# A change to a kernel

A Trainium2 kernel in raw Bass. Each change is traced through the code before it is run; then its result is given, and at the end why.

## The inputs

From the reference program:

~~~python
D_MODEL = 1024
BATCH = 1
SEQ = 512
DEPTH = 1
DEC_BATCH = 8
DEC_SEQ = 4
PAST_LEN = 4096
PAGE_SIZE = 128
MLA_HEADS = 8
QK_NOPE = 64
QK_ROPE = 32
V_HEAD = 64
Q_LORA = 256
KV_LORA = 128
FOX_HEADS = 8
FOX_HEAD_DIM = 64
FOX_W = FOX_HEADS * FOX_HEAD_DIM
MIX_WIDTH = MLA_HEADS * V_HEAD + FOX_W
IN_SIZES = (Q_LORA, KV_LORA, QK_ROPE, FOX_W, FOX_W, FOX_W, FOX_HEADS)
N_IN = sum(IN_SIZES)
IN_SPLITS = tuple(int(v) for v in np.cumsum(IN_SIZES)[:-1])
N_GROUPS = 4
EXPERTS_PER_GROUP = 8
TOP_K = 2
D_EXPERT = 256
Q_BLOCK = 128
ROPE_THETA = 10000.0
EPS = 1e-6
NEG = -1e30
MLA_SCALE = (QK_NOPE + QK_ROPE) ** -0.5
FOX_SCALE = FOX_HEAD_DIM ** -0.5
kernel_name = "hymba_mla_fox_hier_moe_step"
~~~

The reference program's inputs, by name, type and shape:

~~~text
x_prompt: float32 [1, 512, 1024]
x_sample: float32 [8, 4, 1024]
cache_mla_latent: float32 [320, 1, 128, 128]
cache_mla_krope: float32 [320, 1, 128, 32]
cache_fox_k: float32 [320, 1, 128, 8, 64]
cache_fox_v: float32 [320, 1, 128, 8, 64]
cache_fox_logf: float32 [320, 1, 128, 8]
page_table: int32 [8, 32]
c_prompt: float32 [1, 1024]
c_sample: float32 [8, 1024]
w_ada: float32 [1, 1024, 6144]
b_ada: float32 [1, 6144]
g_pre_mix: float32 [1, 1024]
g_post_mix: float32 [1, 1024]
g_pre_ffn: float32 [1, 1024]
g_post_ffn: float32 [1, 1024]
w_in: float32 [1, 1024, 1960]
b_forget: float32 [1, 8]
g_q_lora: float32 [1, 256]
g_kv_lora: float32 [1, 128]
w_uq: float32 [1, 256, 8, 96]
w_uk: float32 [1, 8, 128, 64]
w_uv: float32 [1, 8, 128, 64]
w_o: float32 [1, 1024, 1024]
w_group_router: float32 [1, 1024, 4]
b_group_router: float32 [1, 4]
w_expert_router: float32 [1, 1024, 4, 8]
b_expert_router: float32 [1, 4, 8]
w_gate: float32 [1, 4, 8, 1024, 256]
w_up: float32 [1, 4, 8, 1024, 256]
w_down: float32 [1, 4, 8, 256, 1024]
~~~

## The kernel

This version passes the check below. Parts that the changes do not touch are left out, as marked.

~~~python
from contextlib import ExitStack
import numpy as np
import concourse.bass as bass
from concourse import mybir
F32 = mybir.dt.float32
I32 = mybir.dt.int32
U32 = mybir.dt.uint32
ALU = mybir.AluOpType
ACT = mybir.ActivationFunctionType
AX = mybir.AxisListType
P = 128
D = 1024
KD = D // P
SEQ, NB, NS = 512, 8, 4
RS = NB * NS
PT = SEQ // P
NT = PT + 1
TOK = SEQ + RS
H = 8
QL, KL, R, NOPE, VH, FD = 256, 128, 32, 64, 64, 64
FW = H * FD
PAST, PAGE = 4096, 128
NJ = PAST // P
CJ = 4
NC = NJ // CJ
# ... lines 26 to 35 stand in the diff
FOX_SCALE = FD ** -0.5
HQ = H * NS
CIN = QL + KL + R + H
def side_by_side(tab):
    at, where, parts = 0, {}, []
    for name, a in tab.items():
        where[name] = (at, a.shape[1])
        at += a.shape[1]
        parts.append(a.astype(np.float32))
    return np.concatenate(parts, axis=1), where
def constants():
    p = np.arange(P)
    tab = {}
# ... lines 49 to 59 left out
    half = R // 2
# ... lines 61 to 75 left out
    m[:HQ] = np.tile(np.where(np.arange(NS)[None, :] <= (np.arange(HQ) % NS)[:, None], 0.0, NEG), (1, 2))
    tab["mask_new"] = m
    m = np.zeros((P, P))
    m[0] = 1
    tab["sel_prompt"] = m
    m = np.zeros((P, RS))
    m[1:1 + NB] = np.arange(NB)[:, None] == r[None, :] // NS
    tab["sel_sample"] = m
    tab["quarter"] = (p % QPP)[:, None]
    tab["first8"] = np.tile(8.0 - np.arange(8), (P, 1))
    return side_by_side(tab)
# ... lines 87 to 99 stand in the diff
        self.at = {n: i for i, n in enumerate(names)}
        self.per = [(len(names) + 1) // 2, len(names) // 2]
    def bank(self, name):
        return self.at[name] % 2
    def before(self, name, b):
        i = self.at[name]
        return b * self.per[i % 2] + i // 2
LOOP_UNITS = ([("k", j) for j in range(CJ)] + ["lf"] + [("k", j) for j in range(CJ, NJ)]
              + [("kr", 0)] + [("lat", c) for c in range(3)] + ["qr", ("lat", 3), "fqk", ("kr", 1), ("lat", 4), "cv"]
# ... lines 109 to 115 stand in the diff
        used = [0]
        def region(n):
            used[0] += n
            return ctx.enter_context(nc.sbuf_tensor(f"region{used[0]}", [P, n], F32))
        def sb(n, at=None):
            r, off = at or (region(n), 0)
            return r[:, off:off + n]
        def plus(at, n):
            return at[0], at[1] + n
        def split(v, **k):
            (key, n), = k.items()
            return v.rearrange(f"p (a {key}) -> p a {key}", **k)
        s = {}
        def sem(name):
            if name not in s:
                s[name] = ctx.enter_context(nc.semaphore(name))
            return s[name]
        def bank(i, n=512):
            return ps[:, 512 * i:512 * i + n]
        ctab = sb(cst.shape[1])
        C = {k: ctab[:, at:at + n] for k, (at, n) in where.items()}
# ... lines 137 to 139 left out
        HT0 = (region(KD * TOK), 0)
# ... lines 141 to 143 left out
        ZF0 = (region(NT * 3 * FW), 0)
# ... lines 145 to 149 left out
        krT4 = sb(SEQ)
# ... lines 151 to 167 left out
        SCR = (region(52900 - used[0]), 0)
# ... lines 169 to 226 left out
        wo = split(sb(KD * D, SCR), b=D)
        gb = sb(D, plus(SCR, 8192))
        gbs = sb(D, plus(SCR, 9216))
        yt = [sb(D, plus(SCR, 10240)), sb(D, plus(SCR, 11264))]
        xn2 = [sb(D, plus(SCR, 12288)), sb(D, plus(SCR, 13312))]
        wr = split(sb(KD * 36, plus(SCR, 14336)), b=36)
        rt0 = plus(SCR, 14336 + 288)
        lg = split(sb(NT * 36, rt0), b=36)
        rtmp = [sb(NT * 8, plus(rt0, 340 + 40 * i)) for i in range(8)]
        EW = plus(SCR, 15400)
# ... lines 237 to 267 stand in the diff
        def zdst(i, t):
            r = rows[t]
            return zc[0:r, t, :] if i == 0 else zf[0:r, t, (i - 1) * 512:i * 512]
        @block.sync
        def _(sp):
            sp.dma_start(ctab, cst).then_inc(sem("const_in"), 16)
            sp.dma_start(c9[0:1, :], a["c_prompt"]).then_inc(sem("c_in"), 16)
            sp.dma_start(c9[1:1 + NB, :], a["c_sample"]).then_inc(sem("c_in"), 16)
            w_ada = a["w_ada"][0].rearrange("(k p) n -> p k n", p=P)
            for n in range(12):
# ... lines 278 to 280 left out
                if n == 0:
                    sp.dma_start(b9[0:9, :], a["b_ada"].broadcast_to([9, 6 * D])).then_inc(sem("g_in"), 16)
                    for i, nme in enumerate(names):
                        sp.dma_start(g9[0:9, i, :], a[nme].broadcast_to([9, D])).then_inc(sem("g_in"), 16)
                    for ap, nme in ((gq, "g_q_lora"), (gkv, "g_kv_lora"), (bfg, "b_forget"), (brt[:, 0:NG], "b_group_router")):
                        sp.dma_start(ap, a[nme].broadcast_to([P, ap.shape[1]])).then_inc(sem("vec_in"), 16)
                    sp.dma_start(brt[:, NG:36], a["b_expert_router"].rearrange("l g e -> l (g e)").broadcast_to([P, 32])).then_inc(sem("vec_in"), 16)
# ... lines 288 to 292 left out
            for i in range(4):
# ... lines 294 to 296 left out
                    sp.dma_start(ring[0][:, :, 0:head], w_in[:, :, 0:head]).then_inc(sem("ring0"), 16)
                    sp.dma_start(ring[0][:, :, head:CIN], w_in[:, :, head + 3 * FW:head + 3 * FW + H]).then_inc(sem("ring0"), 16)
# ... lines 299 to 304 stand in the diff
            sp.dma_start(wuv[:, :, :], a["w_uv"][0].rearrange("h c v -> c h v")).then_inc(sem("wu_in"), 16)
            sp.wait_ge(sem("z_d"), 10)
            sp.wait_ge(sem("z_a"), 10)
            for k, (nme, c0) in enumerate((("fk", FW), ("fv", 2 * FW))):
# ... lines 309 to 316 left out
            with sp.Fori(0, NB) as b:
                sp.wait_ge(sem("pv_done0"), b)
                sp.wait_ge(sem("pv_done1"), b)
                sp.dma_start(vnew[0:NS, :], o["s_fv"][bass.ds(b, 1), 0].rearrange("b s h d -> (b s) (h d)")).then_inc(sem("new_in"), 16)
# ... lines 321 to 331 stand in the diff
            sp.dma_start(x[:, 0:PT, :], a["x_prompt"][0].rearrange("(t p) n -> p t n", p=P)).then_inc(sem("rows_in"), 16)
            sp.wait_ge(sem("x_zeroed"), 2)
# ... lines 334 to 339 left out
            def load_expert(e, q, done):
                for src, dst in ((wg, wgu[q][:, :, 0:F]), (wu, wgu[q][:, :, F:2 * F]), (wd, wdn[q][:, :, :])):
# ... lines 342 to 351 stand in the diff
            with sp.Fori(1, EXP // 4) as i:
                for q in range(4):
# ... lines 354 to 372 stand in the diff
            sp.dma_start(o["y_prompt"][0].rearrange("(t p) n -> p t n", p=P), x[:, 0:PT, :]).then_inc(sem("y_out"), 16)
            sp.dma_start(o["y_sample"].rearrange("b s n -> (b s) n"), x[0:RS, PT, :]).then_inc(sem("y_out"), 16)
            sp.wait_ge(sem("y_out"), 32)
# ... lines 376 to 381 stand in the diff
                pool.dma_start(ptab[g:P - QPP + g + 1:QPP, :], a["page_table"].rearrange("b g -> g b"),
                               allow_slow_non_contiguous=True).then_inc(sem("pt_in"), 16)
# ... lines 384 to 387 left out
            pool.tensor_scalar(basef, basef, float(QPP), C["quarter"], ALU.mult, ALU.add).then_inc(sem("idx"), 1)
            pool.wait_ge(sem("idx"), 2)
            q_idx = idx[:, 0:NB].bitcast(U32)
            pool.tensor_copy(q_idx, basef).then_inc(sem("idx"), 1)
            c_idx = idx[:, NB:NB * (NC + 1)].bitcast(U32)
            for c in range(NC):
                pool.tensor_scalar(c_idx[:, c * NB:(c + 1) * NB], basef, float(NC), float(c), ALU.mult, ALU.add).then_inc(sem("idx"), 1)
# ... lines 395 to 404 left out
            def gather(dst, rows_, index, done):
                pool.indirect_dma_start(out=dst, out_offset=None, in_=rows_,
                                        in_offset=bass.IndirectOffsetOnAxis(ap=index, axis=0)).then_inc(done, 16)
# ... lines 408 to 410 left out
            for b in range(NB):
# ... lines 412 to 414 left out
                gather(flat(lfb), lf_rows, q_idx[:, b:b + 1], sem("lf_in"))
                for n in range(2 * NC):
                    if n == 4:
                        if b:
                            pool.wait_ge(sem("pv_done1"), b)
                        gather(flat(lat), lat_rows, q_idx[:, b:b + 1], sem("lat_in"))
                        gather(krb, kr_rows, q_idx[:, b:b + 1], sem("lat_in"))
                    m = 2 * NC * b + n - 4
                    if m >= 0:
                        mb, mn_ = m // (2 * NC), m % (2 * NC)
                        if mn_ < NC:
                            last = ("k", mn_ * CJ + CJ - 1)
                            pool.wait_ge(sem(f"t_ready{U.bank(last)}"), U.before(last, mb) + 1)
# ... lines 428 to 430 left out
                    gather(flat(slot[n % 4]), fk_rows if n < NC else fv_rows,
                           c_idx[:, c * NB + b:c * NB + b + 1], sem(f"slot{n % 4}"))
            pool.wait_ge(sem("mixT_d"), PT)
# ... lines 434 to 480 stand in the diff
            act.activation(cs9[0:9, :], c9[0:9, :], ACT.Silu).then_inc(sem("cs"), 1)
            def norm_stats(v):
                for t in range(NT):
                    if t:
                        act.wait_ge(sem("sq"), NT * v + t)
                    act.activation(ps[:, 0:D], x[:, t, :], ACT.Square, accum_out=st[:, t:t + 1]).then_inc(sem("sq"), 1)
# ... lines 487 to 494 left out
            def hbank(t):
                return ps[:, 2048 + (t % 2) * 1024:2048 + (t % 2) * 1024 + 1024]
# ... lines 497 to 500 left out
            for n in range(0, 20, 2):
# ... lines 502 to 506 left out
                act.activation(d, bank(n % 4)[0:rows[t], 0:d.shape[1]], ACT.Copy).then_inc(sem("z_a"), 1)
# ... lines 508 to 522 left out
            with act.Fori(0, NB) as b:
# ... lines 524 to 564 left out
                for j in range(0, NJ, 2):
# ... lines 566 to 569 left out
                    if j == 12:
                        act.activation(fqk_h[:, :, 0:FD], zf[:, 0:PT, bass.ds(b * FD, FD)], ACT.Copy, scale=FOX_SCALE).then_inc(sem("p_staged"), 1)
                        act.activation(fqk_h[:, :, FD:2 * FD], zf[:, 0:PT, bass.ds(b * FD + FW, FD)], ACT.Copy).then_inc(sem("p_staged"), 1)
                    if j == 16:
                        act.activation(qr_h[:, :, :], qr[:, 0:PT, bass.ds(b * R, R)], ACT.Copy).then_inc(sem("p_staged"), 1)
# ... lines 575 to 577 left out
                act.activation(fqTa[0:FD, :], tb[0:FD, :], ACT.Copy).then_inc(sem("fq"), 1)
                act.activation(fkTa[0:FD, :], tb[FD:2 * FD, :], ACT.Copy).then_inc(*took("fqk"))
                lat_copy(4)
                tb = take("cv")
                act.activation(cv[:, :, :], split(tb[:, 0:PT * VH], b=VH), ACT.Copy).then_inc(*took("cv"))
# ... lines 583 to 602 left out
            for t in range(PT):
                act.wait_ge(sem("mixT_ps"), 2 * t + 1)
                act.activation(hT[:, 0:4, t * P:(t + 1) * P], split(bank(2 * (t % 2)), b=P), ACT.Copy).then_inc(sem("mixT_a"), 1)
            for t in range(NT):
# ... lines 607 to 610 left out
                act.activation(yt[1][0:r, :], ps[0:r, (t % 2) * 1024:(t % 2) * 1024 + 1024], ACT.Square,
# ... lines 612 to 615 left out
            act.wait_ge(sem("mixed"), NT)
            norm_stats(1)
# ... lines 618 to 663 stand in the diff
                act.wait_ge(sem("ysum"), t + 1)
                act.activation(pair[t % 2][0][0:r, :], ysum[t % 2][0:r, :], ACT.Square, accum_out=st[0:r, 30 + t:31 + t]).then_inc(sem("row_sq"), 1)
# ... lines 666 to 668 left out
        def _(pe):
            def mm(out, l, r, start=True, stop=True):
                return pe.matmul(out, l, r, start=start, stop=stop, skip_group_check=True)
            def tr(out, in_):
                return pe.transpose(out, in_, ident[0:in_.shape[0], 0:in_.shape[0]])
# ... lines 674 to 692 left out
            def hbank(t):
                return ps[:, 2048 + (t % 2) * 1024:2048 + (t % 2) * 1024 + 1024]
# ... lines 695 to 1061 left out
            for t in range(NT):
                r = rows[t]
                if t >= 2:
                    pe.wait_ge(sem("h2_a"), t - 1)
                    pe.wait_ge(sem("h2_d"), t - 1)
# ... lines 1067 to 1069 left out
            pe.wait_ge(sem("routing"), 1)
            pe.wait_ge(sem("h2_a"), NT)
            pe.wait_ge(sem("h2_d"), NT)
            cnt_ps = split(bank(3)[:, 0:(NT + 1) * EXP], b=EXP)
            for t in range(NT + 1):
                for u in range(min(t + 1, NT)):
                    w = C["negtri"][:, 0:P] if u == t else C["negtri"][:, P:2 * P]
                    l = mm(cnt_ps[:, t, :], w, both[:, u, :], u == 0, u == min(t, NT - 1))
            l.then_inc(sem("cnt_ps"), 1)
            pe.wait_ge(sem("routing"), 2)
            tr(bank(2)[:, 0:P], over).then_inc(sem("over_ps"), 1)
            pe.wait_ge(sem("routing"), 3)
# ... lines 1082 to 1105 stand in the diff
                if not (isinstance(n, int) and n == 0):
                    pe.wait_ge(sem("h_taken"), n)
                rows_T(q % 2).then_inc(sem("h_ps"), 1)
            def step_down(n, q):
                pe.wait_ge(sem("a_taken"), n + 1)
                if not (isinstance(n, int) and n == 0):
                    pe.wait_ge(sem("y_taken"), n)
                down(q).then_inc(sem("down"), 1)
            def step(i, q, first=False, last=False):
# ... lines 1115 to 1126 stand in the diff
                step(0, q, first=q == 0)
            with pe.Fori(1, EXP // 4 - 1) as i:
                for q in range(4):
                    step(i, q)
            for q in range(4):
# ... lines 1132 to 1151 stand in the diff
            gate_rows(1)
        @block.vector
        def _(dve):
            link = [0]
            def then(ins):
                link[0] += 1
                ins.then_inc(sem("dve_chain"), 1)
                dve.wait_ge(sem("dve_chain"), link[0])
            tt, ts, cp, stt = dve.tensor_tensor, dve.tensor_scalar, dve.tensor_copy, dve.scalar_tensor_tensor
            dve.wait_ge(sem("csT_ps"), 1)
            cp(csT[:, :, :], split(bank(4, KD * 16), b=16)[:, :, 0:9]).then_inc(sem("csT"), 1)
            dve.wait_ge(sem("g_in"), 80)
            for n in range(12):
                dve.wait_ge(sem("ring_used"), n + 1)
                tt(mod[0:9, n * 512:(n + 1) * 512], bank(6 + n % 2)[0:9, :], b9[0:9, n * 512:(n + 1) * 512], ALU.add).then_inc(sem("mod_taken"), 1)
            dve.wait_ge(sem("mod_taken"), 12)
            for v in range(2):
                m = mod[0:9, (3 * v + 1) * D:(3 * v + 2) * D]
                stt(m, m, 1.0, g9[0:9, 2 * v, :], ALU.add, ALU.mult).then_inc(sem("mod_rows"), 1)
                tt(G[0:9, v * D:(v + 1) * D], mod[0:9, (3 * v + 2) * D:(3 * v + 3) * D], g9[0:9, 2 * v + 1, :], ALU.mult).then_inc(sem("G_rows"), 1)
# ... lines 1172 to 1174 left out
            def hbank(t):
                return ps[:, 2048 + (t % 2) * 1024:2048 + (t % 2) * 1024 + 1024]
            def norm_modulate(v, xb):
                dve.wait_ge(sem("sq"), NT * v + NT)
                ts(st[:, 0:NT], st[:, 0:NT], 1.0 / D, EPS, ALU.mult, ALU.add).then_inc(sem("ms"), 1)
# ... lines 1180 to 1183 left out
                for t in range(NT + 1):
                    if t < NT:
                        if t >= 2:
                            dve.wait_ge(sem("xn_used"), NT * v + t - 1)
                        ts(xb[t % 2], x[:, t, :], st[:, 5 + t:6 + t], None, ALU.mult).then_inc(sem("xn"), 1)
                    if t >= 1:
                        m = t - 1
                        dve.wait_ge(sem("xn_used"), NT * v + m + 1)
                        if m < PT:
                            for k in range(KD // 2, KD):
                                ts(hT[:, k, m * P:(m + 1) * P], hbank(m)[:, k * P:(k + 1) * P], modT[:, 16 * v + 8 + k, 0:1],
                                   modT[:, 16 * v + k, 0:1], ALU.mult, ALU.add).then_inc(sem(f"hT_d{v}"), 1)
# ... lines 1196 to 1235 left out
            for t in range(NT):
                then(stt(zc[:, t, 0:QL], zc[:, t, 0:QL], st[:, 10 + t:11 + t], gq, ALU.mult, ALU.mult))
                ins = stt(ckvn[:, t, :], zc[:, t, QL:QL + KL], st[:, 15 + t:16 + t], gkv, ALU.mult, ALU.mult)
# ... lines 1239 to 1306 left out
            with dve.Fori(0, NB) as b:
# ... lines 1308 to 1445 left out
                ts(Osb[:, 0:P], bank(6)[:, 0:P], rin[:, 0:1], None, ALU.mult).then_inc(sem("osb"), 1)
                ts(Osb[:, P:2 * P], bank(6)[:, P:2 * P], rin[:, 1:2], None, ALU.mult).then_inc(sem("osb"), 1)
                p_out(7)
                tb = take("of")
                for p in range(4):
                    for h2 in range(2):
                        at = HQ * p + (2 * p + h2) * NS
                        ins = cp(mixTs[64 * h2:64 * h2 + 64, p, bass.ds(b * NS, NS)], tb[64 * h2:64 * h2 + 64, at:at + NS])
                        if (p, h2) != (3, 1):
                            nxt(ins)
                ins.then_inc(*took("of"))
                tb = take("om")
                cp(olT[:, :, bass.ds(b * NS, NS)], split(tb[:, 0:HQ], b=NS)).then_inc(*took("om"))
# ... lines 1459 to 1463 left out
            cp(hT[:, 0:4, SEQ:TOK], split(bank(7)[:, 0:4 * RS], b=RS)).then_inc(sem("mixTs"), 1)
            cp(hT[:, 4:8, SEQ:TOK], mixTs[:, :, :]).then_inc(sem("mixTs"), 1)
# ... lines 1466 to 1468 left out
            def gates(v):
                dve.wait_ge(sem("gb_ps"), v + 1)
                cp(gb, ps[:, 2048:3072]).then_inc(sem("gb"), 1)
                cp(gbs[0:RS, :], ps[0:RS, 3072:4096]).then_inc(sem("gb"), 1)
# ... lines 1473 to 1475 left out
            for t in range(NT):
                r = rows[t]
                g = gb if t < PT else gbs
                dve.wait_ge(sem("row_sq"), t + 1)
                ts(st[0:r, 20 + t:21 + t], st[0:r, 20 + t:21 + t], 1.0 / D, EPS, ALU.mult, ALU.add).then_inc(sem("row_ms"), 1)
                dve.wait_ge(sem("row_rt"), t + 1)
                then(dve.reciprocal(st[0:r, 25 + t:26 + t], st[0:r, 20 + t:21 + t]))
                then(stt(yt[0][0:r, :], ps[0:r, (t % 2) * 1024:(t % 2) * 1024 + 1024], st[0:r, 25 + t:26 + t], g[0:r, :], ALU.mult, ALU.mult))
                tt(x[0:r, t, :], x[0:r, t, :], yt[0][0:r, :], ALU.add).then_inc(sem("x1_done"), 1)
            dve.wait_ge(sem("x1_done"), NT)
# ... lines 1486 to 1494 stand in the diff
            then(cp(lg[0:RS, PT, :], bank(1)[0:RS, PT * 36:NT * 36]))
            then(tt(lg[:, :, :], lg[:, :, :], brt.unsqueeze(1).broadcast_to([P, NT, 36]), ALU.add))
            v5 = rtmp[0][:, 0:NT]
            ge = split(rtmp[1][:, 0:NT * NG], b=NG)
            then(dve.tensor_reduce(v5, lg[:, :, 0:NG], AX.X, ALU.max))
            tt(ge, lg[:, :, 0:NG], v5.unsqueeze(2).broadcast_to([P, NT, NG]), ALU.subtract).then_inc(sem("router_d"), 1)
            dve.wait_ge(sem("router_a"), 1)
            gw = rtmp[0][:, 5:10]
            then(dve.tensor_reduce(v5, ge, AX.X, ALU.add))
# ... lines 1504 to 1524 left out
            tt(es, es, v5.unsqueeze(2).broadcast_to([P, NT, NE]), ALU.subtract).then_inc(sem("router_d"), 1)
# ... lines 1526 to 1538 left out
            dve.wait_ge(sem("const2_in"), 16)
            for j, hot in enumerate((hot1, hot2)):
                c4 = pick[j].rearrange("p t (g e) -> p t g e", g=NG)
                for g in range(NG):
                    then(tt(c4[:, :, g, :], hot, hotg[:, :, g:g + 1].broadcast_to([P, NT, NE]), ALU.mult))
                then(dve.memset(pick[j][32:64, PT, :], 0.0))
                then(dve.memset(pick[j][64:128, PT, :], 0.0))
            tt(both[:, :, :], pick[0][:, :, :], pick[1][:, :, :], ALU.add).then_inc(sem("routing"), 1)
            dve.wait_ge(sem("cnt_ps"), 1)
# ... lines 1548 to 1618 stand in the diff
            for t in range(NT):
                r = rows[t]
                g = gb if t < PT else gbs
                dve.wait_ge(sem(f"pair_in{t % 2}"), 32 * (t // 2 + 1))
                if t >= 2:
                    dve.wait_ge(sem("y_done"), t - 1)
                then(ts(ysum[t % 2][0:r, :], pair[t % 2][0][0:r, :], wsel[0:r, 0, t:t + 1], None, ALU.mult))
                stt(ysum[t % 2][0:r, :], pair[t % 2][1][0:r, :], wsel[0:r, 1, t:t + 1], ysum[t % 2][0:r, :], ALU.mult, ALU.add).then_inc(sem("ysum"), 1)
                dve.wait_ge(sem("row_sq"), NT + t + 1)
                ts(st[0:r, 30 + t:31 + t], st[0:r, 30 + t:31 + t], 1.0 / D, EPS, ALU.mult, ALU.add).then_inc(sem("row_ms"), 1)
# ... lines 1629 to 1633 left out
                tt(x[0:r, t, :], x[0:r, t, :], yt[0][0:r, :], ALU.add).then_inc(sem("y_done"), 1)
# ... lines 1635 to 1645 left out
def kernel(**inputs):
    import numpy as _np
    import concourse.bacc as _bacc
    from concourse import mybir as _mybir
    from concourse.bass_utils import run_bass_kernel_spmd as _run
    nc = _bacc.Bacc("TRN2", target_bir_lowering=False, num_devices=1)
    arrays, ins, outs = {}, {}, {}
    for name in _INS:
        arr = _np.ascontiguousarray(inputs[name])
        arrays[f"in_{name}_dram"] = arr
        ins[name] = nc.dram_tensor(f"in_{name}_dram", arr.shape, _mybir.dt.from_np(arr.dtype), kind="ExternalInput").ap()
    table, where = constants()
    arrays["constants_dram"] = table
# ... lines 1659 to 1670 stand in the diff
~~~

## The check

Each version is built for the chip and then run in the instruction-level simulator with its race detector on. The run must end, and the outputs must be finite and agree with the reference within bounds. A version can fail by a data race, a semaphore race, a deadlock, NaN or inf, wrong values, a read of memory that it has not written, or a refusal by the build. The simulator fills memory that was never written with NaN and refuses most reads of bytes that still belong to an earlier tile.

## Change 1, to the kernel above

~~~diff
--- before.py
+++ after.py
@@ -26,10 +26,11 @@
 QPP = PAGE // NJ
 NG, NE, F = 4, 8, 256
 EXP = NG * NE
-CAP = P
-KB = -(-TOK // CAP)
-NCOL = EXP * KB
-OVER = 2 * TOK // CAP
+CAP = 64
+OB = 128
+KB = 1 - (CAP - TOK) // OB
+OVER = 2 * TOK // (CAP + 1)
+YROWS = EXP * CAP + OVER * OB
 EPS = 1e-6
 NEG = -1e30
 MLA_SCALE = (NOPE + R) ** -0.5
@@ -87,13 +88,9 @@
 def moe_constants():
     p = np.arange(P)
     tab = {}
-    tab["token"] = np.arange(NT)[None, :] * P + p[:, None]
     tab["first_row"] = np.tile(CAP * np.arange(EXP), (P, 1))
-    tab["first_block"] = np.tile(KB * np.arange(EXP), (P, 1))
-    k, e = 1 + p // EXP, p % EXP
-    tab["over_block"] = (KB * e + k)[:, None]
-    tab["over_expert"] = e[:, None]
-    tab["zeros"] = np.zeros((P, NCOL))
+    tab["over_expert"] = (p % EXP)[:, None]
+    tab["ranks"] = np.tile(OVER - np.arange(OVER), (P, 1))
     return side_by_side(tab)
 class Units:
     def __init__(self, names):
@@ -109,7 +106,7 @@
               + [("lat", c) for c in range(5, 8)] + [("pt", 0), ("pf", 0), ("pf", 1), ("po", 0), ("pt", 1), ("po", 1), ("pt", 2)]
               + [("po", 2), ("pt", 3), ("pm", 0), ("pm", 1), "pn"]
               + [(kind, i + (kind == "pt")) for i in range(3, 7) for kind in ("po", "pt")] + [("po", 7), "of", "om"])
-def layer(nc, a, o, cst, where, h2_rows, block_rows, y_rows, cst2, where2):
+def layer(nc, a, o, cst, where, hs_rows, y_rows, cst2, where2):
     U = Units(LOOP_UNITS)
     with ExitStack() as ctx:
         ps = ctx.enter_context(nc.psum_tensor("ps", [P, 4096], F32))
@@ -237,31 +234,30 @@
         wgu = [split(sb(KD * 2 * F, at), b=2 * F) for at in (ZF0, QA0, SCR, plus(SCR, 6144))]
         wdn = [split(sb(2 * D, at), b=D) for at in (plus(ZF0, 4096), EW, plus(SCR, 4096), plus(SCR, 10240))]
         hg = [sb(D, plus(EW, 2048)), sb(D, plus(EW, 3072))]
-        act_s, act_u = sb(F, plus(EW, 4096)), sb(F, plus(EW, 4352))
-        actT = split(sb(2 * P, plus(EW, 4608)), b=P)
-        hgT = split(sb(KD * P, HT0), b=P)
-        ysb = [sb(D, plus(HT0, D)), sb(D, plus(HT0, 2 * D))]
+        gu_s, act_s = sb(F, plus(EW, 4096)), split(sb(2 * CAP, plus(EW, 4352)), b=CAP)
+        actT = split(sb(2 * CAP, plus(EW, 4480)), b=CAP)
+        hgT = split(sb(KD * CAP, HT0), b=CAP)
+        ysb = [sb(512, plus(HT0, D)), sb(512, plus(HT0, D + 512))]
+        h2r = [sb(D, plus(ZF0, 6144)), hg[0], hg[1], xn2[0], xn2[1]]
+        zero = sb(512, plus(SCR, 20480))
         pair = [[sb(D, plus(ZF0, D * (2 * q + j))) for j in range(2)] for q in range(2)]
         ysum = [sb(D, plus(ZF0, 4 * D)), sb(D, plus(ZF0, 5 * D))]
         qflat = qr.rearrange("p t n -> p (t n)")
         pick = [split(qflat[:, 160 * j:160 * j + 160], b=EXP) for j in range(2)]
         both, place, yplace, scr32 = [split(qflat[:, 160 * j:160 * j + 160], b=EXP) for j in range(2, 6)]
-        tabf = qflat[:, 960:960 + NCOL]
-        tabi = qflat[:, 960 + NCOL:960 + 2 * NCOL].bitcast(U32)
         moe_tab = ncumT[:, 0:cst2.shape[1]]
         C2 = {k: moe_tab[:, at:at + n] for k, (at, n) in where2.items()}
-        placef = split(krT4[:, 0:4 * NT], b=NT)
-        placei = split(krT4[:, 20:20 + 4 * NT], b=NT).bitcast(U32)
+        placef = split(krT4[:, 0:2 * NT], b=NT)
+        placei = split(krT4[:, 20:20 + 2 * NT], b=NT).bitcast(U32)
         wsel = split(krT4[:, 40:40 + 2 * NT], b=NT)
         over = krT4[:, 64:64 + P]
-        overT, rank, osel = krT4[:, 304:304 + P], krT4[:, 193:194], krT4[:, 280:280 + 2 * OVER]
+        overT, rank, osel = krT4[:, 304:304 + P], krT4[:, 193:194], krT4[:, 280:280 + OVER]
         ybase = [krT4[:, 432 + EXP * q:432 + EXP * (q + 1)] for q in range(2)]
-        olistf = krT4[:, 204:204 + 2 * OVER + 1]
-        olisti = krT4[:, 224:224 + 2 * OVER + 1].bitcast(I32)
-        ocolf = krT4[:, 250:251]
-        ocoli = krT4[:, 251:252].bitcast(U32)
+        olistf = krT4[:, 204:204 + OVER + 1]
+        olisti = krT4[:, 224:224 + OVER + 1].bitcast(I32)
         KIND_F, KIND_M = 0, 1
-        y_blocks = y_rows.rearrange("(c p) n -> c p n", p=CAP)
+        h_blocks = hs_rows.rearrange("(c p) n -> c p n", p=CAP)
+        y_blocks = y_rows.rearrange("(c p) (h n) -> c h p n", p=CAP, h=2)
         block = ctx.enter_context(nc.Block())
         rows = [P] * PT + [RS]
         names = ["g_pre_mix", "g_post_mix", "g_pre_ffn", "g_post_ffn"]
@@ -299,6 +295,10 @@
                 else:
                     at = head + (i - 1) * FW
                     sp.dma_start(ring[n % 3][:, :, :], w_in[:, :, at:at + FW]).then_inc(sem(f"ring{n % 3}"), 16)
+            sp.wait_ge(sem("zeroed"), 1)
+            for q in range(8):
+                sp.dma_start(hs_rows.rearrange("(p c) (h n) -> p (c h) n", p=P, h=2)[:, 8 * q:8 * q + 8, :],
+                             zero.unsqueeze(1).broadcast_to([P, 8, 512])).then_inc(sem("hs_zero"), 16)
             sp.wait_ge(sem("modT"), 1)
             sp.dma_start(wuq[:, :, :], a["w_uq"][0].rearrange("(k p) h n -> p k (h n)", p=P)).then_inc(sem("wu_in"), 16)
             sp.dma_start(wuk[:, :, :], a["w_uk"][0].rearrange("h c n -> c h n")).then_inc(sem("wu_in"), 16)
@@ -321,11 +321,6 @@
                 sp.dma_start(cnew[0:NS, :], o["s_ckv"][bass.ds(b, 1), 0].rearrange("b s n -> (b s) n")).then_inc(sem("new_in"), 16)
             sp.wait_ge(sem("loop_done"), 3)
             sp.dma_start(moe_tab, cst2).then_inc(sem("const2_in"), 16)
-            for m in range(OVER):
-                sp.dma_start(y_blocks[EXP + m], ctab[:, 0:D]).then_inc(sem("c_in"), 16)
-            sp.wait_ge(sem("c_in"), 32 + 16 * OVER)
-            sp.wait_ge(sem("const2_in"), 16)
-            sp.dma_start(block_rows, C2["zeros"]).then_inc(sem("table_zero"), 16)
             sp.dma_start(wo[:, :, :], a["w_o"][0].rearrange("(k p) n -> p k n", p=P)).then_inc(sem("wo_in"), 16)
             sp.wait_ge(sem("mixT_a"), PT)
             sp.wait_ge(sem("mixT_d"), PT)
@@ -342,10 +337,6 @@
                     sp.dma_start(dst, src[bass.ds(e, 1)].rearrange("e p k f -> (e p) k f")).then_inc(done, 16)
             for q in range(2):
                 load_expert(q, q, sem(f"ew_in{q}"))
-            for t in range(NT):
-                sp.wait_ge(sem("h2_a"), t + 1)
-                sp.wait_ge(sem("h2_d"), t + 1)
-                sp.dma_start(h2_rows[t * P:t * P + rows[t], :], xn2[t % 2][0:rows[t], :]).then_inc(sem(f"h2_out{t % 2}"), 16)
             sp.wait_ge(sem("x1_done"), NT)
             for q in range(2, 4):
                 load_expert(q, q, sem(f"ew_in{q}"))
@@ -354,19 +345,20 @@
                     sp.wait_ge(sem("down"), 4 * i + q - 3)
                     load_expert(4 * i + q, q, sem(f"ew_in{q}"))
             sp.wait_ge(sem("olist"), 1)
-            flag = sp.value_load(olisti[0:1, 2 * OVER:2 * OVER + 1], min_val=0, max_val=OVER)
+            flag = sp.value_load(olisti[0:1, OVER:OVER + 1], min_val=0, max_val=OVER)
             with sp.If(flag > 0):
                 sp.wait_ge(sem("down"), EXP)
                 for m in range(OVER):
                     if m:
-                        sp.wait_ge(sem("down"), EXP + m)
-                    c = sp.value_load(olisti[0:1, m:m + 1], min_val=0, max_val=NCOL - 1)
-                    e = sp.value_load(olisti[0:1, OVER + m:OVER + m + 1], min_val=0, max_val=EXP - 1)
+                        sp.wait_ge(sem("down"), EXP + 2 * m)
+                    e = sp.value_load(olisti[0:1, m:m + 1], min_val=0, max_val=EXP - 1)
                     load_expert(e, 0, sem("ew_in0"))
-                    sp.dma_start(ocolf, block_rows[:, bass.ds(c, 1)], allow_slow_non_contiguous=True).then_inc(sem("ocol_in"), 16)
-                    sp.wait_ge(sem("y_taken"), EXP + 2 * m + 2)
-                    sp.dma_start(y_blocks[EXP + m], ysb[0]).then_inc(sem("y_out0"), 16)
-                    sp.wait_ge(sem("y_out0"), 8 * EXP + 16 * (m + 1))
+                    for half in range(2):
+                        n = 2 * m + half
+                        sp.wait_ge(sem("y_taken"), EXP + n + 1)
+                        for h in range(2):
+                            sp.dma_start(y_blocks[EXP + n, h], ysb[0][64 * h:64 * h + 64, :]).then_inc(sem("y_out0"), 16)
+                        sp.wait_ge(sem("y_out0"), 16 * EXP + 32 * (n + 1))
                 sp.drain()
             sp.nop().then_inc(sem("over_done"), 1)
             sp.wait_ge(sem("y_done"), NT)
@@ -376,6 +368,7 @@
         @block.gpsimd
         def _(pool):
             pool.memset(x[:, PT, :], 0.0).then_inc(sem("x_zeroed"), 1)
+            pool.memset(zero, 0.0).then_inc(sem("zeroed"), 1)
             ptab = idx[:, NB * (NC + 1):NB * (NC + 1) + NB].bitcast(I32)
             pool.wait_ge(sem("const_in"), 16)
             for g in range(QPP):
@@ -434,47 +427,40 @@
             pool.wait_ge(sem("mixT_a"), PT)
             pool.memset(x[:, PT, :], 0.0).then_inc(sem("x_zeroed"), 1)
             pool.wait_ge(sem("placed"), 1)
-            pool.wait_ge(sem("const2_in"), 16)
             pool.tensor_copy(placei[:, :, :], placef[:, :, :]).then_inc(sem("placei"), 1)
             pool.tensor_copy(olisti, olistf).then_inc(sem("olist"), 1)
             pool.wait_ge(sem("placei"), 1)
-            pool.wait_ge(sem("table_zero"), 16)
-            flat_table = block_rows.rearrange("p (n o) -> (p n) o", o=1)
+            pool.wait_ge(sem("hs_zero"), 128)
+            pool.wait_ge(sem("h2_a"), NT)
+            pool.wait_ge(sem("h2_d"), NT)
             for t in range(NT):
                 for j in range(2):
-                    pool.indirect_dma_start(out=flat_table, in_=C2["token"][0:rows[t], t:t + 1], in_offset=None,
+                    pool.indirect_dma_start(out=hs_rows, in_=h2r[t][0:rows[t], :], in_offset=None,
                                             out_offset=bass.IndirectOffsetOnAxis(ap=placei[0:rows[t], j, t:t + 1], axis=0)
                                             ).then_inc(sem("scattered"), 16)
             pool.wait_ge(sem("scattered"), 32 * NT)
-            pool.dma_start(tabf, block_rows).then_inc(sem("table_in"), 16)
-            pool.wait_ge(sem("table_in"), 16)
-            pool.tensor_copy(tabi, tabf).then_inc(sem("placei"), 1)
-            pool.wait_ge(sem("placei"), 2)
-            pool.wait_ge(sem("h2_out0"), 48)
-            pool.wait_ge(sem("h2_out1"), 32)
             for n in range(EXP):
                 if n >= 2:
                     pool.wait_ge(sem("h_ps"), n - 1)
-                gather(hg[n % 2], h2_rows, tabi[:, KB * n:KB * n + 1], sem(f"hg_in{n % 2}"))
+                pool.dma_start(hg[n % 2][0:CAP, :], h_blocks[n]).then_inc(sem(f"hg_in{n % 2}"), 16)
             pool.wait_ge(sem("olist"), 1)
-            flag = pool.value_load(olisti[0:1, 2 * OVER:2 * OVER + 1], min_val=0, max_val=OVER)
+            flag = pool.value_load(olisti[0:1, OVER:OVER + 1], min_val=0, max_val=OVER)
             with pool.If(flag > 0):
                 pool.wait_ge(sem("h_ps"), EXP)
-                for m in range(OVER):
-                    pool.wait_ge(sem("ocol_in"), 16 * (m + 1))
-                    pool.tensor_copy(ocoli, ocolf).then_inc(sem("ocoli"), 1)
-                    pool.wait_ge(sem("ocoli"), m + 1)
-                    gather(hg[0], h2_rows, ocoli, sem("hg_in0"))
-                    pool.wait_ge(sem("hg_in0"), 8 * EXP + 16 * (m + 1))
+                for n in range(2 * OVER):
+                    if n:
+                        pool.wait_ge(sem("h_ps"), EXP + n)
+                    pool.dma_start(hg[0][0:CAP, :], h_blocks[EXP + n]).then_inc(sem("hg_in0"), 16)
+                    pool.wait_ge(sem("hg_in0"), 8 * EXP + 16 * (n + 1))
                 pool.drain()
             pool.wait_ge(sem("over_done"), 1)
-            pool.wait_ge(sem("y_out0"), 16 * (EXP // 2))
-            pool.wait_ge(sem("y_out1"), 16 * (EXP // 2))
+            pool.wait_ge(sem("y_out0"), 32 * (EXP // 2))
+            pool.wait_ge(sem("y_out1"), 32 * (EXP // 2))
             for t in range(NT):
                 if t >= 2:
                     pool.wait_ge(sem("paired"), t - 1)
                 for j in range(2):
-                    gather(pair[t % 2][j][0:rows[t], :], y_rows, placei[0:rows[t], 2 + j, t:t + 1], sem(f"pair_in{t % 2}"))
+                    gather(pair[t % 2][j][0:rows[t], :], y_rows, placei[0:rows[t], j, t:t + 1], sem(f"pair_in{t % 2}"))
         @block.scalar
         def _(act):
             act.wait_ge(sem("c_in"), 32)
@@ -618,46 +604,54 @@
             modulate(1)
             for t in range(NT):
                 act.wait_ge(sem("h2_ps"), t + 1)
-                if t >= 2:
-                    act.wait_ge(sem(f"h2_out{t % 2}"), 16 * (t // 2))
-                act.activation(xn2[t % 2][0:rows[t], 0:512], hbank(t)[0:rows[t], 0:512], ACT.Copy).then_inc(sem("h2_a"), 1)
+                act.activation(h2r[t][0:rows[t], 0:512], hbank(t)[0:rows[t], 0:512], ACT.Copy).then_inc(sem("h2_a"), 1)
             act.wait_ge(sem("router_d"), 1)
             act.activation(rtmp[1][:, 0:NT * NG], rtmp[1][:, 0:NT * NG], ACT.Exp).then_inc(sem("router_a"), 1)
             act.wait_ge(sem("router_d"), 2)
             act.activation(rtmp[3], rtmp[3], ACT.Exp).then_inc(sem("router_a"), 1)
-            def act_step(n, q):
+            def act_step(n):
                 act.wait_ge(sem("gu"), n + 1)
                 if not (isinstance(n, int) and n == 0):
-                    act.wait_ge(sem("act_u"), n)
-                act.activation(act_s, bank(2, F), ACT.Silu).then_inc(sem("silu"), 1)
+                    act.wait_ge(sem("a_ps"), n)
+                act.activation(gu_s, bank(2, F), ACT.Copy).then_inc(sem("gu_taken"), 1)
+            def act_gate(n):
+                act.wait_ge(sem("a_ps"), n + 1)
                 if not (isinstance(n, int) and n == 0):
-                    act_out(n - 1, (q - 1) % 4)
+                    act.wait_ge(sem("a_taken"), n)
+                act.activation(act_s[:, :, :], split(bank(3, 2 * P), b=P)[:, :, 0:CAP], ACT.Silu).then_inc(sem("silu"), 1)
             def act_out(n, q):
                 act.wait_ge(sem("down"), n + 1)
                 if not (isinstance(n, int) and n < 2):
-                    act.wait_ge(sem(f"y_out{q % 2}"), (n - q % 2) * 8)
-                act.activation(ysb[q % 2], ps[:, 2048:3072], ACT.Copy).then_inc(sem("y_taken"), 1)
+                    act.wait_ge(sem(f"y_out{q % 2}"), (n - q % 2) * 16)
+                act.activation(ysb[q % 2], bank(4), ACT.Copy).then_inc(sem("y_taken"), 1)
                 act.wait_ge(sem("y_taken"), n + 1)
-                act.dma_start(y_blocks[bass.ds(n, 1)].rearrange("c p n -> (c p) n"), ysb[q % 2]).then_inc(sem(f"y_out{q % 2}"), 16)
+                for h in range(2):
+                    act.dma_start(y_blocks[bass.ds(n, 1), h].rearrange("c p n -> (c p) n"), ysb[q % 2][64 * h:64 * h + 64, :]).then_inc(sem(f"y_out{q % 2}"), 16)
             for q in range(4):
-                act_step(q, q)
+                act_step(q)
+                if q:
+                    act_out(q - 1, q - 1)
+                act_gate(q)
             with act.Fori(1, EXP // 4) as i:
                 for q in range(4):
-                    act_step(4 * i + q, q)
+                    act_step(4 * i + q)
+                    act_out(4 * i + q - 1, (q - 1) % 4)
+                    act_gate(4 * i + q)
             act_out(EXP - 1, 3)
             act.wait_ge(sem("olist"), 1)
-            flag = act.value_load(olisti[0:1, 2 * OVER:2 * OVER + 1], min_val=0, max_val=OVER)
+            flag = act.value_load(olisti[0:1, OVER:OVER + 1], min_val=0, max_val=OVER)
             with act.If(flag > 0):
-                act.wait_ge(sem("y_out1"), 16 * (EXP // 2))
-                act.wait_ge(sem("y_out0"), 16 * (EXP // 2))
-                for m in range(OVER):
-                    act.wait_ge(sem("gu"), EXP + m + 1)
-                    act.activation(act_s, bank(2, F), ACT.Silu).then_inc(sem("silu"), 1)
-                    act.wait_ge(sem("down"), EXP + m + 1)
-                    if m:
-                        act.wait_ge(sem("y_out0"), 8 * EXP + 16 * m)
-                    for half in range(2):
-                        act.activation(ysb[0][:, half * 512:half * 512 + 512], bank(4 + half), ACT.Copy).then_inc(sem("y_taken"), 1)
+                act.wait_ge(sem("y_out1"), 32 * (EXP // 2))
+                act.wait_ge(sem("y_out0"), 32 * (EXP // 2))
+                for n in range(2 * OVER):
+                    act.wait_ge(sem("gu"), EXP + n + 1)
+                    act.activation(gu_s, bank(2, F), ACT.Copy).then_inc(sem("gu_taken"), 1)
+                    act.wait_ge(sem("a_ps"), EXP + n + 1)
+                    act.activation(act_s[:, :, :], split(bank(3, 2 * P), b=P)[:, :, 0:CAP], ACT.Silu).then_inc(sem("silu"), 1)
+                    act.wait_ge(sem("down"), EXP + n + 1)
+                    if n:
+                        act.wait_ge(sem("y_out0"), 16 * EXP + 32 * n)
+                    act.activation(ysb[0], bank(4), ACT.Copy).then_inc(sem("y_taken"), 1)
                 act.drain()
             for t in range(NT):
                 r = rows[t]
@@ -1082,24 +1076,25 @@
             mm(bank(2)[:, P:P + 1], C["negtri"][:, 0:P], overT[:, 0:1])
             mm(bank(2)[:, 2 * P:3 * P], overT, C["negtri"][:, 0:P]).then_inc(sem("over_ps"), 1)
             pe.wait_ge(sem("routing"), 4)
-            mm(bank(2)[:, 0:2 * OVER], C["negtri"][:, P:2 * P], osel).then_inc(sem("over_ps"), 1)
+            mm(bank(2)[:, 0:OVER], C["negtri"][:, P:2 * P], osel).then_inc(sem("over_ps"), 1)
             pe.wait_ge(sem("placed"), 1)
             def rows_T(q2):
                 for k in range(KD):
-                    l = tr(ps[:, k * P:(k + 1) * P], hg[q2][:, k * P:(k + 1) * P])
+                    l = tr(ps[:, k * CAP:(k + 1) * CAP], hg[q2][0:CAP, k * P:(k + 1) * P])
                 return l
             def gate_up(q):
                 for k in range(KD):
-                    l = mm(bank(2), hgT[:, k, :], wgu[q][:, k, :], k == 0, k == KD - 1)
+                    mm(bank(2)[0:CAP, 0:F], hgT[:, k, :], wgu[q][:, k, 0:F], k == 0, k == KD - 1)
+                    l = mm(bank(2)[CAP:2 * CAP, 0:F], hgT[:, k, :], wgu[q][:, k, F:2 * F], k == 0, k == KD - 1)
                 return l
             def act_T():
                 for k in range(2):
-                    l = tr(bank(3)[:, k * P:(k + 1) * P], act_u[:, k * P:(k + 1) * P])
+                    l = tr(bank(3)[:, k * P:(k + 1) * P], gu_s[:, k * P:(k + 1) * P])
                 return l
             def down(q):
-                for half in range(2):
-                    for k in range(2):
-                        l = mm(bank(4 + half), actT[:, k, :], wdn[q][:, k, half * 512:half * 512 + 512], k == 0, k == 1)
+                for k in range(2):
+                    for half in range(2):
+                        l = mm(bank(4)[CAP * half:CAP * half + CAP, :], actT[:, k, :], wdn[q][:, k, half * 512:half * 512 + 512], k == 0, k == 1)
                 return l
             def step_rows(n, q):
                 pe.wait_ge(sem(f"hg_in{q % 2}"), (n - q % 2) * 8 + 16)
@@ -1115,12 +1110,16 @@
                 n = 4 * i + q
                 pe.wait_ge(sem(f"ew_in{q}"), 48 * i + 48)
                 pe.wait_ge(sem("h_taken"), n + 1)
+                if not first:
+                    pe.wait_ge(sem("gu_taken"), n)
                 gate_up(q).then_inc(sem("gu"), 1)
                 if not last:
                     step_rows(n + 1, (q + 1) % 4)
                 if not first:
                     step_down(n - 1, (q - 1) % 4)
-                pe.wait_ge(sem("act_u"), n + 1)
+                pe.wait_ge(sem("gu_taken"), n + 1)
+                if not first:
+                    pe.wait_ge(sem("a_taken"), n)
                 act_T().then_inc(sem("a_ps"), 1)
             step_rows(0, 0)
             for q in range(4):
@@ -1132,20 +1131,20 @@
                 step(EXP // 4 - 1, q, last=q == 3)
             step_down(EXP - 1, 3)
             pe.wait_ge(sem("olist"), 1)
-            flag = pe.value_load(olisti[0:1, 2 * OVER:2 * OVER + 1], min_val=0, max_val=OVER)
+            flag = pe.value_load(olisti[0:1, OVER:OVER + 1], min_val=0, max_val=OVER)
             with pe.If(flag > 0):
                 pe.wait_ge(sem("y_taken"), EXP)
-                for m in range(OVER):
-                    pe.wait_ge(sem("hg_in0"), 8 * EXP + 16 * (m + 1))
+                for n in range(2 * OVER):
+                    pe.wait_ge(sem("hg_in0"), 8 * EXP + 16 * (n + 1))
                     rows_T(0).then_inc(sem("h_ps"), 1)
-                    pe.wait_ge(sem("h_taken"), EXP + m + 1)
-                    pe.wait_ge(sem("ew_in0"), 12 * EXP + 48 * (m + 1))
+                    pe.wait_ge(sem("h_taken"), EXP + n + 1)
+                    pe.wait_ge(sem("ew_in0"), 12 * EXP + 48 * (n // 2 + 1))
                     gate_up(0).then_inc(sem("gu"), 1)
-                    pe.wait_ge(sem("act_u"), EXP + m + 1)
+                    pe.wait_ge(sem("gu_taken"), EXP + n + 1)
                     act_T().then_inc(sem("a_ps"), 1)
-                    pe.wait_ge(sem("a_taken"), EXP + m + 1)
+                    pe.wait_ge(sem("a_taken"), EXP + n + 1)
                     down(0).then_inc(sem("down"), 1)
-                    pe.wait_ge(sem("y_taken"), EXP + 2 * m + 2)
+                    pe.wait_ge(sem("y_taken"), EXP + n + 1)
                 pe.drain()
             pe.wait_ge(sem("y_taken"), EXP)
             pe.wait_ge(sem("over_done"), 1)
@@ -1486,9 +1485,7 @@
             norm_modulate(1, xn2)
             for t in range(NT):
                 dve.wait_ge(sem("h2_ps"), t + 1)
-                if t >= 2:
-                    dve.wait_ge(sem(f"h2_out{t % 2}"), 16 * (t // 2))
-                cp(xn2[t % 2][0:rows[t], 512:D], hbank(t)[0:rows[t], 512:D]).then_inc(sem("h2_d"), 1)
+                cp(h2r[t][0:rows[t], 512:D], hbank(t)[0:rows[t], 512:D]).then_inc(sem("h2_d"), 1)
             dve.wait_ge(sem("lg_ps"), 1)
             then(dve.memset(lg[:, PT, :], 0.0))
             then(cp(lg[:, 0:PT, :], split(bank(1)[:, 0:PT * 36], b=36)))
@@ -1548,71 +1545,61 @@
             cnt_ps = split(bank(3)[:, 0:(NT + 1) * EXP], b=EXP)
             then(ts(place[:, :, :], cnt_ps[:, 0:NT, :], -1.0, -1.0, ALU.mult, ALU.add))
             for k in range(1, KB):
-                then(ts(over[:, (k - 1) * EXP:k * EXP], cnt_ps[:, NT, :], -1.0 - CAP * k, None, ALU.is_le))
+                then(ts(over[:, (k - 1) * EXP:k * EXP], cnt_ps[:, NT, :], -1.0 - CAP - OB * (k - 1), None, ALU.is_le))
             dve.sem_inc(sem("routing"), 1)
             dve.wait_ge(sem("over_ps"), 1)
             cp(overT, bank(2)[:, 0:P]).then_inc(sem("routing"), 1)
             dve.wait_ge(sem("over_ps"), 2)
             then(ts(rank, bank(2)[:, P:P + 1], -1.0, None, ALU.mult))
             dve.wait_ge(sem("routing"), 3)
-            then(ts(osel[:, 0:OVER], C["first8"][:, 0:OVER], rank, overT[:, 0:1], ALU.is_equal, ALU.mult))
-            then(ts(osel[:, OVER:2 * OVER], osel[:, 0:OVER], C2["over_expert"], None, ALU.mult))
-            eb = C2["first_block"].unsqueeze(1).broadcast_to([P, NT, EXP])
+            then(ts(osel, C2["ranks"], rank, overT[:, 0:1], ALU.is_equal, ALU.mult))
+            ts(osel, osel, C2["over_expert"], None, ALU.mult).then_inc(sem("routing"), 1)
             rb = C2["first_row"].unsqueeze(1).broadcast_to([P, NT, EXP])
             then(tt(yplace[:, :, :], rb, place[:, :, :], ALU.add))
-            then(dve.memset(both[:, :, :], 0.0))
             then(cp(ybase[0], C2["first_row"]))
             for k in range(1, KB):
-                then(ts(ybase[1], bank(2)[:, 2 * P + (k - 1) * EXP:2 * P + k * EXP], float(CAP), float(CAP * (EXP + OVER - k)), ALU.mult, ALU.add))
+                first = CAP + OB * (k - 1)
+                then(ts(ybase[1], bank(2)[:, 2 * P + (k - 1) * EXP:2 * P + k * EXP], float(OB), float(EXP * CAP + OVER * OB - first), ALU.mult, ALU.add))
                 then(tt(ybase[0], ybase[1], ybase[0], ALU.subtract))
-                then(ts(scr32[:, :, :], place[:, :, :], float(CAP * k), None, ALU.is_ge))
-                then(tt(both[:, :, :], both[:, :, :], scr32[:, :, :], ALU.add))
+                then(ts(scr32[:, :, :], place[:, :, :], float(first), None, ALU.is_ge))
                 then(tt(scr32[:, :, :], scr32[:, :, :], ybase[0].unsqueeze(1).broadcast_to([P, NT, EXP]), ALU.mult))
                 then(tt(yplace[:, :, :], yplace[:, :, :], scr32[:, :, :], ALU.add))
                 then(cp(ybase[0], ybase[1]))
-            ts(osel[:, 0:OVER], osel[:, 0:OVER], C2["over_block"], None, ALU.mult).then_inc(sem("routing"), 1)
-            then(ts(place[:, :, :], place[:, :, :], float(NCOL), None, ALU.mult))
-            then(stt(place[:, :, :], both[:, :, :], 1.0 - CAP * NCOL, place[:, :, :], ALU.mult, ALU.add))
-            then(tt(place[:, :, :], place[:, :, :], eb, ALU.add))
             for j in range(2):
-                for kind, v in enumerate((place, yplace)):
-                    then(tt(scr32[:, :, :], pick[j][:, :, :], v[:, :, :], ALU.mult))
-                    then(dve.tensor_reduce(placef[:, 2 * kind + j, :], scr32[:, :, :], AX.X, ALU.add))
+                then(tt(scr32[:, :, :], pick[j][:, :, :], yplace[:, :, :], ALU.mult))
+                then(dve.tensor_reduce(placef[:, j, :], scr32[:, :, :], AX.X, ALU.add))
             dve.wait_ge(sem("over_ps"), 3)
-            then(ts(olistf[:, 0:2 * OVER], bank(2)[:, 0:2 * OVER], -1.0, None, ALU.mult))
-            dve.tensor_reduce(olistf[:, 2 * OVER:2 * OVER + 1], over, AX.X, ALU.add).then_inc(sem("placed"), 1)
+            then(ts(olistf[:, 0:OVER], bank(2)[:, 0:OVER], -1.0, None, ALU.mult))
+            dve.tensor_reduce(olistf[:, OVER:OVER + 1], over, AX.X, ALU.add).then_inc(sem("placed"), 1)
             def rows_in():
-                return cp(hgT.rearrange("p k n -> p (k n)"), ps[:, 0:D])
+                return cp(hgT.rearrange("p k n -> p (k n)"), ps[:, 0:KD * CAP])
             def act_in():
-                return cp(actT.rearrange("p k n -> p (k n)"), bank(3)[:, 0:2 * P])
-            def dve_step(n, first=False, last=False):
-                dve.wait_ge(sem("silu"), n + 1)
-                if not first:
-                    dve.wait_ge(sem("a_ps"), n)
-                tt(act_u, act_s, bank(2)[:, F:2 * F], ALU.mult).then_inc(sem("act_u"), 1)
+                return tt(actT[:, :, :], act_s[:, :, :], split(bank(3, 2 * P), b=P)[:, :, CAP:2 * CAP], ALU.mult)
+            def dve_step(n, last=False):
                 if not last:
+                    dve.wait_ge(sem("gu"), n + 1)
                     dve.wait_ge(sem("h_ps"), n + 2)
                     rows_in().then_inc(sem("h_taken"), 1)
-                dve.wait_ge(sem("a_ps"), n + 1)
+                dve.wait_ge(sem("silu"), n + 1)
+                if not (isinstance(n, int) and n == 0):
+                    dve.wait_ge(sem("down"), n)
                 act_in().then_inc(sem("a_taken"), 1)
             dve.wait_ge(sem("h_ps"), 1)
             rows_in().then_inc(sem("h_taken"), 1)
             for q in range(4):
-                dve_step(q, first=q == 0)
+                dve_step(q)
             with dve.Fori(1, EXP // 4 - 1) as i:
                 for q in range(4):
                     dve_step(4 * i + q)
             for q in range(4):
                 dve_step(EXP - 4 + q, last=q == 3)
             dve.wait_ge(sem("olist"), 1)
-            flag = dve.value_load(olisti[0:1, 2 * OVER:2 * OVER + 1], min_val=0, max_val=OVER)
+            flag = dve.value_load(olisti[0:1, OVER:OVER + 1], min_val=0, max_val=OVER)
             with dve.If(flag > 0):
-                for m in range(OVER):
-                    dve.wait_ge(sem("h_ps"), EXP + m + 1)
+                for n in range(2 * OVER):
+                    dve.wait_ge(sem("h_ps"), EXP + n + 1)
                     rows_in().then_inc(sem("h_taken"), 1)
-                    dve.wait_ge(sem("silu"), EXP + m + 1)
-                    tt(act_u, act_s, bank(2)[:, F:2 * F], ALU.mult).then_inc(sem("act_u"), 1)
-                    dve.wait_ge(sem("a_ps"), EXP + m + 1)
+                    dve.wait_ge(sem("silu"), EXP + n + 1)
                     act_in().then_inc(sem("a_taken"), 1)
                 dve.drain()
             gates(1)
@@ -1659,12 +1646,11 @@
     cst = nc.dram_tensor("constants_dram", table.shape, _mybir.dt.float32, kind="ExternalInput").ap()
     for i, (name, shape) in enumerate(_OUTS):
         outs[name] = nc.dram_tensor(f"out_{i}_dram", shape, _mybir.dt.float32, kind="ExternalOutput").ap()
-    h2_rows = nc.dram_tensor("h2_rows", (TOK, D), _mybir.dt.float32, kind="Internal").ap()
-    block_rows = nc.dram_tensor("block_rows", (CAP, NCOL), _mybir.dt.float32, kind="Internal").ap()
-    y_rows = nc.dram_tensor("y_rows", ((EXP + OVER) * CAP, D), _mybir.dt.float32, kind="Internal").ap()
+    hs_rows = nc.dram_tensor("hs_rows", (YROWS, D), _mybir.dt.float32, kind="Internal").ap()
+    y_rows = nc.dram_tensor("y_rows", (YROWS, D), _mybir.dt.float32, kind="Internal").ap()
     table2, where2 = moe_constants()
     arrays["moe_constants_dram"] = table2
     cst2 = nc.dram_tensor("moe_constants_dram", table2.shape, _mybir.dt.float32, kind="ExternalInput").ap()
-    layer(nc, ins, outs, cst, where, h2_rows, block_rows, y_rows, cst2, where2)
+    layer(nc, ins, outs, cst, where, hs_rows, y_rows, cst2, where2)
     r = _run(nc, [arrays], core_ids=[0])
     return tuple(r.results[0][f"out_{i}_dram"] for i in range(len(_OUTS)))
~~~

### Trace

1. The hunks, in order.
- Constants: CAP 128→64, OB=128. KB = 1 − (−480//128) = 5, OVER = 1088//65 = 16, YROWS = 2048 + 2048 = 4096.
- `moe_constants`: token, block and zeros tables dropped, `ranks` added.
- Buffers: `gu_s`, `act_s`, `actT`, `hgT`, `ysb` reshaped; `h2r`, `zero` and `h_blocks` new; osel/olist slices use OVER.
- sync: `hs_zero` DMAs added; the `y_blocks` fill from `ctab`, table zeroing and h2_rows stores removed; overflow runs in halves.
- gpsimd: scatters h2 rows into `hs_rows`, then plain block loads.
- scalar: copies gate/up out of bank 2, Silu from bank 3, output from bank 4.
- tensor: 64-column tiles in banks 0, 2, 3, 4.
- vector: placement rewritten, the fourth `routing` increment moved, `act_in` becomes a product.
- `kernel`: `h2_rows` and `block_rows` replaced by `hs_rows`, `y_rows` resized.

2. Does the capacity arithmetic cover every token? Blocks start at places 0, 64, 192, 320 and 448; the last ends at 575, and the largest place is 543. Overflow count: sixteen experts at 65 tokens need 1040 of 1088 picks, so 16 is the maximum. `over` gets 4·32 = 128 columns. The thresholds are −65, −193, −321, −449, matching `first` = 64, 192, 320, 448. Covered.

3. Does the row index agree with the block list? `osel[:, i]` is set where rank = 16 − i, so block m = 16 − rank. `ybase[1]` = −128·rank + 4096 − first, hence row = 2048 + 128·(16 − rank) + place − first. The first trip replaces `first_row`, and later trips replace the previous base through `tt(ybase[0], ybase[1], ybase[0], ALU.subtract)`. Consistent with `h_blocks[EXP + n]`, n = 2m + half: 32 + 32 = 64 blocks of 64 rows = 4096.

4. Small slices of `krT4`: over 64–192, rank 193, olistf 204–221, olisti 224–241, osel 280–296, overT 304–432, ybase 432–496. No overlap.

5. The moved `routing` increment. PE waits for routing values 1, 2, 3, 4. The increments are: `both` →1, `dve.sem_inc` →2, `cp(overT, ...)` →3, and now `ts(osel, osel, C2["over_expert"], None, ALU.mult).then_inc(sem("routing"), 1)` →4. On 4, PE issues
`mm(bank(2)[:, 0:OVER], C["negtri"][:, P:2 * P], osel).then_inc(sem("over_ps"), 1)`.
It writes bank 2, columns 0–15, all 128 partitions.

6. What does DVE still read in bank 2 after value 4? The loop `ts(ybase[1], bank(2)[:, 2 * P + (k - 1) * EXP:2 * P + k * EXP], ...)` for k = 1..4 reads columns 256–288, 288–320, 320–352 and 352–384, on all partitions. These come after the increment in program order. DVE's next wait on PE is `dve.wait_ge(sem("over_ps"), 3)`, after the loop. PE has no wait between routing 4 and the matmul.
The removed code put the fourth increment on `ts(osel[:, 0:OVER], ..., C2["over_block"], ...)`, after the loop, so those reads were complete before PE wrote. Now matmul and reads are unordered.

7. Does it matter that columns differ? The matmul writes 0–15 and the reads are at 256–384, so no byte is shared, and `first_mm` clears bits rather than data. The Trainium skill's PSUM page states, however, that a TensorE write and a VectorE read in one bank × quadrant collide even at disjoint columns. It says to guard by bank and quadrant, not address. All four quadrants are touched by both sides. On a likely timeline the matmul runs while DVE is in `tt(yplace...)` or the `cp`, but that is timing only; no semaphore gives an order. This is a bank conflict in the sense of the check.

8. Expert PSUM layout. `gate_up` writes bank 2 partitions 0–63 and 64–127 as two interleaved groups. The same PSUM page makes the zero region bank × written quadrants, so the starts do not clear each other. `down` does likewise in bank 4. The transposed gate is columns 0–63 and the up part 64–127 of each 128, as Silu and `act_in` read them. Each operand has legal start partitions 0 and 64.

9. Expert semaphores, n = 0, 5, 31. Bank 2: PE waits gu_taken n before gate_up n. Bank 3: act_T n waits a_taken n; ACT reads after a_ps n+1, DVE after silu n+1, so the two readers are ordered. Bank 4: down waits y_taken n. hgT: rows_in n+1 waits gu n+1. actT waits down n; gu_s waits a_ps n; act_s waits a_taken n.
For n = 5: PE does gu(5), rows(6), down(4), which needs a_taken 5 from DVE step 4 and silu 5, already issued by ACT before `act_step(5)`. For n = 31 `last` skips the rows. No cycle appears.

10. Counts. Two DMAs per expert give 32·16 = 512 = 16·EXP on each y_out; `(n - q % 2) * 16` at n = 2 is 32. Overflow waits continue 16·EXP + 32(n+1). `ew_in0` is 384 + 48 per m, and `hg_in0` is 256 + 16 per n. They agree.

11. New `h2r` storage. ZF0+6144 lies beyond wgu[0] and wdn[0] (ending at 6144) and inside 7680. hg[0], hg[1] follow wdn[1] in EW. xn2[0], xn2[1] were last read as norm rows by PE before the h2 transposes. Block loads into hg follow `pool.wait_ge(sem("scattered"), 32 * NT)`, so the scatter's reads are finished.

12. `hs_rows`: eight DMAs zero 64 half-rows per partition, 128 in the count, and the pool waits for it before scattering. Unfilled slots are zeros. `y_rows` rows gathered all belong to computed blocks, since any overflow makes the flag positive. `zero` at SCR+20480 lies past EW's end at 20264; which earlier buffers share those bytes stands in lines left out, so nothing is concluded there.

13. Weighing: the placement arithmetic and the expert pipeline hold up. The early `routing` increment leaves PE's bank 2 write unordered with four DVE reads of bank 2, on every schedule as far as ordering goes. It arises before any expert runs. The forecast is a race reported as a PSUM bank conflict; the remaining doubt is whether the detector counts disjoint columns.

Verdict before the run: it fails with a data race (chance of passing: 18 in 100).

### Result

The version failed with a data race.

~~~text
PsumBankConflict: PSUM bank conflict (core 0): DVE READ(ps) and the earlier PE WRITE(ps) both use PSUM bank 2, partitions 0-31, and nothing orders them: the earlier instruction is PE instruction #5815 and engine DVE is only synchronized with PE instructions through #5814.
Prior Instruction I-4255 :  PE Matmult wait:S[routing]>=4 out=[dt.float32@ps_set+1024:[[4096, 128], [1, 16]]] in=[dt.float32@region27729_set+280:[[512, 128], [1, 16]], dt.float32@region2193_set+512:[[2193, 128], [1, 128]]] start_tensor_calc=True stop_tensor_calc=True tile_size=(128, 128) tile_position=(0, 0)  update:S[over_ps]++1
Current Instruction I-7073 : DVE TensorScalarPtr wait:S[dve_chain]>=141 out=[dt.float32@region27729_set+464:[[512, 128], [1, 32]]] in=[dt.float32@ps_set+1280:[[4096, 128], [1, 32]], 128, 4032] op0=AluOpType.mult reverse0=False op1=AluOpType.add reverse1=False apply_transpose=False is_tensor_scalar_addr=False is_scalar_tensor_tensor=False is_tensor_tensor_scan=False negate_second_output=False  update:S[dve_chain]++1
~~~

## Trying a fix

Steps 5 to 7 found it: the early fourth `routing` increment releases PE #5815 (I-4255, ps+1024), while I-7073 reads ps+1280 for `ybase[1]`, k = 1, knowing PE only through #5814. PE must wait until all four bank 2 reads finish, so the increment belongs after the loop.

~~~diff
--- before.py
+++ after.py
@@ -1554,5 +1554,4 @@
             dve.wait_ge(sem("routing"), 3)
             then(ts(osel, C2["ranks"], rank, overT[:, 0:1], ALU.is_equal, ALU.mult))
-            ts(osel, osel, C2["over_expert"], None, ALU.mult).then_inc(sem("routing"), 1)
             rb = C2["first_row"].unsqueeze(1).broadcast_to([P, NT, EXP])
             then(tt(yplace[:, :, :], rb, place[:, :, :], ALU.add))
@@ -1566,4 +1565,5 @@
                 then(tt(yplace[:, :, :], yplace[:, :, :], scr32[:, :, :], ALU.add))
                 then(cp(ybase[0], ybase[1]))
+            ts(osel, osel, C2["over_expert"], None, ALU.mult).then_inc(sem("routing"), 1)
             for j in range(2):
                 then(tt(scr32[:, :, :], pick[j][:, :, :], yplace[:, :, :], ALU.mult))
~~~

Each bank 2 read in the loop goes through `then`, so all four have completed before the moved instruction raises `routing` to 4. The counts stay the same, `osel` is untouched by the loop, and DVE needs nothing from PE inside it, so no deadlock arises. The remaining risk is a fault that the stop hid: the bytes of `zero` shared with left-out buffers, or the new expert pipeline and overflow branch. Chance of passing: 77 in 100.

The patched version passed the check.

The patched version passed, so the named conflict is gone and the check found no second fault behind it. The patch cures the fault: all four reads complete before PE is released. The try's "must" is too strong: an order either way is enough, and a DVE wait for `over_ps` 3 before the loop would also give one, because the matmul writes only columns 0 to 15 and leaves the data in columns 256 to 383 alone. It gives up only the possible overlap of that matmul with the placement loop, and the capacity change stays whole. The run does not show whether the overflow branch was taken, and the patched version was not run on a chip.

## Why change 1 failed

The rule, from the message, is that two engines using one PSUM bank and partition group must be ordered, even at disjoint columns. In the earlier kernel the fourth `routing` increment sat on the `C2["over_block"]` product after the loop, behind reads that `then` had completed.

By the Trainium skill's PSUM page, a TensorE write and a VectorE read overlapping in one bank and quadrant raise `PSUM_COLLISION` and can return wrong data. A chip is exposed whenever the two meet in time; not run.

The trace in hindsight. Steps 5 to 7 decided it: step 5 found the moved increment, step 6 the four reads left behind it, step 7 the bank rule. Step 12 is false in one number: "EW's end at 20264". `actT` now holds 2·64 = 128 columns from 4480, so the end is 15400 + 4608 = 20008; 20264 is the old extent, and `zero` lies past either. Step 1's "64-column tiles in banks 0, 2, 3, 4" does not hold for bank 3, where each `act_T` transpose still writes 128 columns; nothing later rests on it. Step 12 left open which earlier buffers share the bytes of `zero`, because those lines are left out; the check of the patched version reported nothing there. The first result settles step 13's doubt: disjoint columns do count.

To carry over. When a semaphore increment that releases TensorE into a PSUM bank is moved earlier, list every VectorE or ScalarE read or write in that bank and the 32-partition quadrants that TensorE writes, and see that a wait still orders each of them before or after TensorE's write, whatever columns each side uses.
